# A change to a kernel

A Trainium2 kernel in raw Bass. Each change is traced through the code before it is run; then its result is given, and at the end why.

## The inputs

From the reference program:

~~~python
D_MODEL = 1024
BATCH = 1
SEQ = 256
DEPTH = 1
GRID_W = 64
CTX_LEN = 256
EPS = 1e-6
MLSTM_HEADS = 4
MLSTM_DH = 128
MLSTM_W = MLSTM_HEADS * MLSTM_DH
MLSTM_GATES = 2 * 2 * MLSTM_HEADS
MLSTM_CHUNK = 128
ATTN_Q_HEADS = 8
ATTN_KV_HEADS = 2
ATTN_GROUP = ATTN_Q_HEADS // ATTN_KV_HEADS
ATTN_DH = 64
ATTN_Q_W = ATTN_Q_HEADS * ATTN_DH
ATTN_KV_W = ATTN_KV_HEADS * ATTN_DH
WINDOW = 128
ATTN_BLOCK = 128
ROPE_BASE = 10000.0
ROPE_AXIS_FREQS = ATTN_DH // 4
N_BRANCH = 2
IN_SIZES = (MLSTM_W, MLSTM_W, MLSTM_W, MLSTM_W, MLSTM_GATES,
            ATTN_Q_W, ATTN_KV_W, ATTN_KV_W, N_BRANCH * D_MODEL)
D_IN = 4 * MLSTM_W + MLSTM_GATES + ATTN_Q_W + 2 * ATTN_KV_W + N_BRANCH * D_MODEL
PEER_HEADS = 8
PEER_N_KEYS = 128
PEER_N_EXPERTS = PEER_N_KEYS * PEER_N_KEYS
PEER_KEY_DIM = 256
PEER_HALF = PEER_KEY_DIM // 2
PEER_TOPK = 16
PEER_BLOCK = 128
D_MIX = D_MODEL
D_FOURIER = D_MIX // 4
FOURIER_GROUPS = 4
D_FG = D_FOURIER // FOURIER_GROUPS
HEAD_DIM = 64
CONV_WIDTH = 3
def setup_inputs(seed=0):
    out = dict(first_inputs(seed))
    for name, value in second_inputs(seed + 1).items():
        if name != "x":
            out[name + "_2"] = value
    return out
def setup_inputs(seed=0):
    import zlib
    import numpy as np
    out = dict(_drawn_inputs(seed))
    spreads = {}
    factors = {'mlstm_norm_g': 3.467,
     'attn_q_norm_g': 8.0,
     'attn_k_norm_g': 8.0,
     'attn_sink': 8.0,
     'norm1_2': 3.029,
     'norm2_2': 3.413,
     'rpb_2': 8.0,
     'b_rg_2': 64.0,
     'b_re_2': 8.0}
    for name, (base, spread) in spreads.items():
        noise = np.random.default_rng([zlib.crc32(name.encode()), seed]).standard_normal(out[name].shape)
        drawn = base * np.exp(spread * noise) if base else spread * noise
        out[name] = __import__('jax').numpy.asarray(drawn.astype(out[name].dtype))
    for name, factor in factors.items():
        out[name] = (out[name] * factor).astype(out[name].dtype)
    return out
~~~

## The kernel

This version passes the check below. Parts that the changes do not touch are left out, as marked.

~~~python
from contextlib import ExitStack
import numpy as np
# ... lines 3 to 8 stand in the diff
X = mybir.AxisListType.X
P = 128
D = 1024
KD = D // P
T = 256
NT = T // P
# ... lines 15 to 17 left out
SLAB = 4096
SLOTS = 4
# ... lines 20 to 22 left out
DH = 64
ATT_SCALE = float(DH) ** -0.5
UNITS = NT * AH
RH = 8
TOPK = 16
NKEY = 128
HALF_E1 = NKEY // 2
GROUP = 8
# ... lines 31 to 33 left out
QUAD = 4
ROOM = 32
QUADS = NE // QUAD
# ... lines 37 to 46 stand in the diff
S_PEER = S_QUERY + 4
HALF_SLABS = HALF_E1 // 4
S_K2 = S_PEER + 4 * HALF_SLABS
# ... lines 50 to 70 left out
for _name, _w in (("b_gates", 16), ("g_mlstm", 512), ("g_q", DH), ("g_k", DH), ("sink", AH),
                  ("b_router", NG + NE)):
# ... lines 73 to 78 stand in the diff
        def sb(name, n, dt=F32):
# ... lines 80 to 91 stand in the diff
        conds = sb("conds", KD * 2 * ROOM)
        mod = sb("mod", 2 * 6 * KD * 2)
        gain = sb("gain", KD)
        rstd = sb("rstd", T)
        stat = sb("stat", 4 * 2 * UNITS)
        small = sb("small", 640)
        pick = sb("pick", 3 * T)
        ps = ctx.enter_context(nc.psum_tensor("ps", [P, 8 * 512], F32))
        def bank(b, n=512, at=0):
            return ps[:, b * 512 + at:b * 512 + at + n]
# ... lines 102 to 104 left out
        def colv(name):
            o, w = COLS[name]
            return col[:, o:o + w]
# ... lines 108 to 110 left out
        def at(t, o, n):
            return t[:, o:o + n]
        ident, ones, iota = const("ident"), const("ones"), const("iota")
# ... lines 114 to 139 left out
        probsT = [at(big, 19052, 512), at(big, 19564, 512)]
# ... lines 141 to 148 left out
        sigG = scratch
# ... lines 150 to 165 stand in the diff
        vN2 = at(big, 2048, 2048)
# ... lines 167 to 212 left out
        slab_loaded = [sem(f"slab_loaded{i}") for i in range(SLOTS)]
# ... lines 214 to 217 left out
        ctx2_loaded = sem("ctx2_loaded")
# ... lines 219 to 222 left out
        mod_stored = sem("mod_stored")
# ... lines 224 to 228 left out
        norm_done = sem("norm_done")
        bank_filled = sem("bank_filled")
# ... lines 231 to 244 left out
        kT_stored = sem("kT_stored")
# ... lines 246 to 275 left out
        rscores_stored = sem("rscores_stored")
        top_ready = sem("top_ready")
# ... lines 278 to 282 left out
        oh2_ready = sem("oh2_ready")
# ... lines 284 to 290 stand in the diff
        conv_ready = sem("conv_ready")
# ... lines 292 to 297 left out
        adarow_stored = sem("adarow_stored")
# ... lines 299 to 318 left out
        dve_step = sem("dve_step")
# ... lines 320 to 325 stand in the diff
        @block.sync
        def _(sp):
            def load(n, slot, value):
                if value is not None:
                    sp.wait_ge(slab_used, value)
                sp.dma_start(slab[slot][:, :], w_stream[n]).then_inc(slab_loaded[slot], 16)
# ... lines 332 to 353 left out
        def _(pool):
            pool.wait_ge(pick_ready, NT)
            groups = T // GROUP
            for half in range(2):
                with pool.Fori(0, groups // 2) as g:
                    for s in range(2):
                        pool.wait_ge(oh1_ready, g * 2 + (half * groups + s + 1))
                        o1 = oh1[s].rearrange("p (m e) -> p m e", m=GROUP)
                        nc.gpsimd.tensor_tensor(
                            o1, o1, pick[:, bass.ds(g * (2 * GROUP) + (s * GROUP + 2 * T), GROUP)].unsqueeze(2)
                            .broadcast_to([P, GROUP, HALF_E1]), ALU.mult).then_inc(ohw_ready, 1)
        @block.scalar
        def _(act):
            steps = [0]
            def step(ins):
                steps[0] += 1
                ins.then_inc(act_step, 1)
                act.wait_ge(act_step, steps[0])
            act.dma_start(conds[:, :], cond).then_inc(cond_loaded, 16)
            for dst, src in ((cst, consts), (col, cols), (row, rows), (xT, x_t), (hcT, ctx_t)):
                act.dma_start(dst[:, :], src).then_inc(inputs_loaded, 16)
            act.wait_ge(cond_loaded, 16)
            nc.scalar.activation(conds[:, :], conds[:, :], ACT.Silu).then_inc(cond_ready, 1)
# ... lines 377 to 385 stand in the diff
                if shift is not None:
                    for k in range(KD):
                        act.wait_ge(norm_scaled, NORM_SCALED[i] + k + 1)
                        nc.scalar.activation(dst[:, k * T:(k + 1) * T], dst[:, k * T:(k + 1) * T],
                                             ACT.Identity, bias=shift(k)).then_inc(norm_done, 1)
            unit = [0]
            def empty(dst, func=ACT.Copy, scale=1.0, src=None):
                u = unit[0]
                unit[0] += 1
                act.wait_ge(bank_filled, u + 1)
# ... lines 396 to 403 left out
            for c in range(4):
                u = unit[0]
                unit[0] += 1
                act.wait_ge(bank_filled, u + 1)
                nc.scalar.activation(gat[:, c * 16:(c + 1) * 16], bank(u % 8, 16), ACT.Copy)
                nc.scalar.activation(akN[:, c * P:(c + 1) * P], bank(u % 8, P, 16), ACT.Copy)
                nc.scalar.activation(avN[:, c * P:(c + 1) * P], bank(u % 8, P, 16 + P),
                                     ACT.Copy).then_inc(bank_emptied, 1)
# ... lines 412 to 424 left out
            for c in range(2):
                act.wait_ge(kT_filled, c + 1)
# ... lines 427 to 436 stand in the diff
                    act.wait_ge(num_filled, n - 1)
                else:
                    act.wait_ge(cloc_filled, 6)
                nc.scalar.activation(pair[n % 2], bank(1 + n % 2), ACT.Copy).then_inc(smatT_stored, 1)
            act.wait_ge(hms_ready, 1)
            nc.scalar.activation(small[:, 512:520], small[:, 512:520], ACT.Sqrt).then_inc(hrstd_ready, 1)
            act.wait_ge(qkms_ready, 1)
            nc.scalar.activation(small[:, 520:544], small[:, 520:544], ACT.Sqrt).then_inc(qkrstd_ready, 1)
            def turned(n, dst):
                act.wait_ge(turn_filled, n + 1)
                nc.scalar.activation(dst, bank(n % 8), ACT.Copy).then_inc(turn_stored, 1)
# ... lines 448 to 480 left out
                turned(6 + n, aT[:, n * 512:(n + 1) * 512])
# ... lines 482 to 487 stand in the diff
                for b in range(4):
# ... lines 489 to 514 stand in the diff
            norm(3, hcT, lambda k: modc(1, 0, k, 1))
            norm(4, hT, lambda k: modc(1, 0, k, 0))
# ... lines 517 to 526 left out
            for n, dst in enumerate((tCS[:, 0:512], tCS[:, 512:1024], foT, catT[:, 0:512])):
                act.wait_ge(four_filled, n + 1)
                nc.scalar.activation(dst, bank(n % 2), ACT.Copy).then_inc(four_stored, 1)
# ... lines 530 to 543 left out
            with act.Fori(0, n_rounds) as r:
                with act.Fori(0, QUADS) as q:
# ... lines 546 to 553 left out
                    nc.scalar.activation(ye[:, 512:1024], bank(1), ACT.Copy).then_inc(ye_high, 1)
            norm(6, None, None)
            act.wait_ge(norm_done, NORM_DONE[6] + KD)
# ... lines 557 to 559 left out
        def _(pe):
            def weights(n, i=None):
                v = 16 * (n // SLOTS + 1)
                pe.wait_ge(slab_loaded[n % SLOTS], v if i is None else i * 16 + v)
                return slab[n % SLOTS]
# ... lines 565 to 567 left out
            def mm(*a, signal=None, **kw):
                ins = nc.tensor.matmul(*a, **kw)
                if signal is not None:
                    ins.then_inc(signal, 1)
                elif spent[0]:
                    ins.then_inc(slab_used, 1)
                    spent[0] = False
            def slab_done():
                assert not spent[0]
                spent[0] = True
            def chain(dst, pairs, signal=None):
                for k, (a, b) in enumerate(pairs):
                    last = k == len(pairs) - 1
# ... lines 581 to 609 stand in the diff
                pe.wait_ge(norm_sq, i + 1)
                chain(bank(b, T), [(ones, sq[:, k * T:(k + 1) * T]) for k in range(KD)], norm_sum)
# ... lines 612 to 623 left out
            def by_feature(h, w, j):
                return [(w[:, k, j * P:(j + 1) * P], h[:, k * T:(k + 1) * T]) for k in range(KD)]
            def k_view(n, width=512):
                return weights(n)[:, 0:KD * width].rearrange("p (k n) -> p k n", k=KD)
            pe.wait_ge(norm_done, 2 * KD)
# ... lines 629 to 660 left out
            for n in range(8):
                pe.wait_ge(diag_ready, n + 1)
# ... lines 663 to 668 stand in the diff
                    o = h * T + c * P
# ... lines 670 to 672 left out
            for n in range(6):
# ... lines 674 to 678 left out
                for h in range(HEADS):
# ... lines 680 to 685 stand in the diff
                pe.wait_ge(smat_ready, n + 1)
# ... lines 687 to 715 left out
            def attention(blk):
                first = blk * UNITS
                def keys(h):
                    if blk == 0:
                        kv, base = h // 4, h % 2
# ... lines 721 to 753 left out
                for u in range(first, first + UNITS):
                    turn_probs(u)
                    if u > first:
                        apply(u - 1)
# ... lines 758 to 764 stand in the diff
            pe.wait_ge(m_ready, 1)
            pe.wait_ge(head_stored, UNITS)
            for i, src in enumerate((hN, aN)):
# ... lines 768 to 790 left out
            pe.wait_ge(norm_done, 3 * KD)
# ... lines 792 to 798 left out
            for t in range(NT):
                for b in range(4):
                    for j in range(4):
                        hp = 4 * b + j
# ... lines 803 to 805 left out
            pe.wait_ge(rscores_stored, 8)
            zeros512 = cst[:, CONSTS["window"][0]:CONSTS["window"][0] + 512]
            pe.wait_ge(zeros_ready, 1)
            def open_sums():
                for b in range(4):
                    mm(bank(4 + b), ones, zeros512, start=True, stop=True)
            open_sums()
# ... lines 813 to 833 stand in the diff
                        pe.wait_ge(choice_ready, t + 1)
                        for i in range(3):
                            ins = nc.tensor.transpose(bank(t, P, i * P), choice[t][:, i * P:(i + 1) * P], ident)
                        ins.then_inc(choiceT_filled, 1)
                    pe.wait_ge(pick_ready, NT)
                def gates(g, s, half=half):
                    n = g * 2 + (half * groups + s)
                    pe.wait_ge(ohw_ready, n + 1)
                    pe.wait_ge(oh2_ready, n + 1)
# ... lines 843 to 850 stand in the diff
                with pe.Fori(1, groups // 2) as g:
# ... lines 852 to 871 stand in the diff
            pe.wait_ge(norm_done, 5 * KD)
            w = k_view(S_K2)
            for j in range(4):
                fill([(0, T, by_feature(hT, w, j)), (T, T, by_feature(hcT, w, j))])
# ... lines 876 to 936 left out
            with pe.Fori(0, n_rounds) as r:
                with pe.Fori(0, QUADS) as q:
# ... lines 939 to 949 left out
                    for b in range(2):
                        for s in range(4):
                            w = weights(S_MOE + 4 * b + s, ring).rearrange("p (e k n) -> p e k n", e=QUAD, k=2)
                            for k2 in range(2):
                                for e in range(QUAD):
                                    k = 2 * s + k2
                                    mm(ps[32 * e:32 * e + 32, b * 512:(b + 1) * 512],
                                       xg[:, k * P + e * ROOM:k * P + (e + 1) * ROOM], w[:, e, k2, :],
                                       start=k == 0, stop=k == KD - 1,
                                       signal=hidden_filled if (k, e) == (KD - 1, QUAD - 1) else None)
# ... lines 960 to 965 left out
                    for f in range(4):
                        w = weights(S_MOE + 8 + f, ring).rearrange("p (e n) -> p e n", e=QUAD)
                        for b in range(2):
                            for e in range(QUAD):
                                o = (3, 1)[b] * 512
                                mm(ps[32 * e:32 * e + 32, o:o + 512],
                                   heT[:, f * P + e * ROOM:f * P + (e + 1) * ROOM], w[:, e, b * 512:(b + 1) * 512],
                                   start=f == 0, stop=f == 3,
                                   signal=down_filled if (f, b, e) == (3, 1, QUAD - 1) else None)
# ... lines 975 to 980 left out
                    for c in range(KD):
                        mm(bank(4 + c // 2, T, (c % 2) * T), ye[:, c * P:(c + 1) * P], selT, start=False, stop=True,
                           skip_group_check=True, signal=scattered if c == KD - 1 else None)
# ... lines 984 to 986 left out
        def _(dve):
            V = nc.vector
            steps = [0]
            def step(ins):
                steps[0] += 1
                ins.then_inc(dve_step, 1)
                dve.wait_ge(dve_step, steps[0])
            dve.wait_ge(inputs_loaded, 16 * 5)
            def squares(i, src):
                sq = scratch[:, (i % 2) * 2048:(i % 2) * 2048 + 2048]
                V.tensor_tensor(sq, src[:, :], src[:, :], ALU.mult).then_inc(norm_sq, 1)
            def norm(i, src, dst, g, scale):
# ... lines 999 to 1008 left out
                for k in range(KD):
                    V.scalar_tensor_tensor(out=dst[:, k * T:(k + 1) * T], in0=src[:, k * T:(k + 1) * T],
                                           scalar=gain[:, k:k + 1], in1=rstd[:, :], op0=ALU.mult,
                                           op1=ALU.mult).then_inc(norm_scaled if scale is not None else norm_done, 1)
            squares(0, xT)
            squares(1, hcT)
# ... lines 1015 to 1028 stand in the diff
            L2 = small
            li, fg, soft, lf = L2[:, 0:32], L2[:, 32:64], L2[:, 64:96], L2[:, 96:128]
# ... lines 1031 to 1039 left out
            dve.wait_ge(norm_done, 2 * KD)
# ... lines 1041 to 1050 left out
            V.tensor_tensor(lf, lf, soft, ALU.subtract).then_inc(lf_ready, 1)
# ... lines 1052 to 1063 left out
            dve.wait_ge(bank_filled, UNITS_B1)
            for n in range(8):
# ... lines 1066 to 1070 left out
                ins = V.tensor_reduce(rmax[:, 4 * n:4 * n + 4], rowb, X, ALU.max)
                if p >= 2:
# ... lines 1073 to 1078 stand in the diff
            ex = lambda q: exin[:, 8 * q:8 * q + 8].rearrange("p (d h) -> p d h", d=2)
            eo = lambda q: exout[:, 8 * q:8 * q + 8].rearrange("p (d h) -> p d h", d=2)
# ... lines 1081 to 1099 left out
            for n in range(4):
                dd = h3(decay[:, n * 512:(n + 1) * 512])
                V.tensor_tensor(dd, dd, lmax[:, 4 * n:4 * n + 4].unsqueeze(2).broadcast_to([P, HEADS, P]),
                                ALU.subtract).then_inc(decay_in, 1)
# ... lines 1104 to 1117 left out
            for n in range(6):
# ... lines 1119 to 1123 left out
                src, dst = (state[0][d], state[0][d]) if p < 2 else (state[0][d], state[1][d])
                if p == 0:
                    V.tensor_tensor(dst, ps4(4), bc(new), ALU.mult).then_inc(cloc_used, 1)
                    dve.wait_ge(cloc_used, n + 1)
                else:
                    V.tensor_tensor(t1, ps4(4), bc(new), ALU.mult).then_inc(cloc_used, 1)
# ... lines 1130 to 1135 stand in the diff
                p, d = n // 2, n % 2
# ... lines 1137 to 1139 left out
            for n in range(4):
# ... lines 1141 to 1144 left out
                V.tensor_tensor(t1, t1, ps4(6), ALU.add).then_inc(num_used, 1)
# ... lines 1146 to 1152 left out
                dst = h3(hN[:, lc * 512:(lc + 1) * 512])
# ... lines 1154 to 1199 left out
            def attention(blk, dst):
# ... lines 1201 to 1221 left out
                def finish(u):
# ... lines 1223 to 1229 left out
                    half = (h // 4 if blk == 0 else h % 2) * DH
# ... lines 1231 to 1244 left out
            dve.wait_ge(bank_emptied, UNITS_B1)
            for b in range(4):
# ... lines 1247 to 1249 left out
                V.tensor_tensor(merged[:, o:o + 512], tmpm[0], tmpm[1], ALU.add).then_inc(merged_ready, 1)
                dve.wait_ge(merged_ready, b + 1)
            def residual(block_, part, base, src=0):
                for j in range(KD):
                    if src == 0:
                        dve.wait_ge(y_filled, base + 1 + j // 4)
                    x = xT[:, j * T:(j + 1) * T]
                    V.scalar_tensor_tensor(out=x, in0=bank(src + j // 2, T, (j % 2) * T), scalar=modc(block_, part, j),
                                           in1=x, op0=ALU.mult, op1=ALU.add).then_inc(x_updated, 1)
# ... lines 1259 to 1263 left out
            def top16(src, val, idx):
                step(V.max(val[:, 0:8], src))
                step(V.max_index(idx[:, 0:8], val[:, 0:8], src))
                step(V.match_replace(src, val[:, 0:8], src, BIG_NEG))
                step(V.max(val[:, 8:16], src))
                step(V.max_index(idx[:, 8:16], val[:, 8:16], src))
            s3 = top1.rearrange("p (h q a) -> p h q a", h=RH, q=2)
            i3 = idx1.rearrange("p (h q a) -> p h q a", h=RH, q=2)
# ... lines 1272 to 1294 stand in the diff
                    step(V.tensor_tensor(big3(tmpr), big3(tmpr), i3[:, :, q, :].unsqueeze(2).broadcast_to(shape), ALU.mult))
                    step(V.tensor_reduce(choice[t][:, q * P:(q + 1) * P], tmpr.rearrange("p (n a) -> p n a", a=TOPK),
# ... lines 1297 to 1302 stand in the diff
                step(V.tensor_reduce(zsum[:, 0:RH], cv, X, ALU.add))
                step(V.reciprocal(zsum[:, 0:RH], zsum[:, 0:RH]))
                V.tensor_tensor(cv, cv, zsum[:, 0:RH].unsqueeze(2).broadcast_to([P, RH, TOPK]),
                                ALU.mult).then_inc(choice_ready, 1)
                dve.wait_ge(choice_ready, t + 1)
            dve.wait_ge(pick_ready, NT)
# ... lines 1309 to 1314 stand in the diff
                        dve.wait_ge(gate_filled, n - 1)
                    o = g * (2 * GROUP) + s * GROUP
                    V.tensor_tensor(oh1[s].rearrange("p (m e) -> p m e", m=GROUP),
                                    iota[:, half * HALF_E1:(half + 1) * HALF_E1].unsqueeze(1)
# ... lines 1319 to 1325 left out
                def weigh(g, s, half=half):
# ... lines 1327 to 1329 left out
                    V.tensor_tensor(w, bank(s).rearrange("p (m e) -> p m e", m=GROUP), w, ALU.mult).then_inc(weight_ready, 1)
                for s in range(2):
                    one_hots(0, s)
                dve.wait_ge(gelu_ready, (half + 1) * 2 * HALF_SLABS)
                with dve.Fori(1, groups // 2) as g:
                    for s in range(2):
                        weigh(g - 1, s)
# ... lines 1337 to 1342 stand in the diff
            dve.wait_ge(ctx2_loaded, 16)
            squares(3, hcT)
# ... lines 1345 to 1351 left out
            dve.wait_ge(bank_emptied, UNITS_B1 + UNITS_Q + UNITS_B2)
# ... lines 1353 to 1440 left out
def constants():
    f = np.float32
    c = np.zeros((P, N_CONST), f)
    def put(name, a):
        o, w = CONSTS[name]
        c[:, o:o + w] = np.asarray(a, f).reshape(P, w)
# ... lines 1447 to 1477 left out
def kernel(**inputs):
# ... lines 1479 to 1483 left out
    slabs = np.zeros((N_SLABS, P, SLAB), np.float32)
    def put(n, w):
        w = by_rows(w).reshape(P, -1)
# ... lines 1487 to 1493 stand in the diff
    put(S_V, w[:, 1024:1536])
    put(S_O, w[:, 1536:2048])
    put(S_GKV, np.concatenate([w[:, 2048:2064], w[:, 2576:2832]], axis=1))
    put(S_AQ, w[:, 2064:2576])
    for s in range(4):
        put(S_MG + s, w[:, 2832 + s * 512:2832 + (s + 1) * 512])
        put(S_QUERY + s, a["peer_w_query"][0][:, s * 512:(s + 1) * 512])
    put(S_BM, a["w_branch_m"][0])
    put(S_BA, a["w_branch_a"][0])
# ... lines 1503 to 1509 stand in the diff
        slabs[s0:s0 + HALF_SLABS] = u[half * HALF_SLABS:(half + 1) * HALF_SLABS]
        slabs[s0 + HALF_SLABS:s0 + 2 * HALF_SLABS] = v[half * HALF_SLABS:(half + 1) * HALF_SLABS]
# ... lines 1512 to 1553 left out
    args = [nc.dram_tensor(k, v.shape, mybir.dt.from_np(v.dtype), kind="ExternalInput").ap() for k, v in arrays.items()]
    args.append(nc.dram_tensor("out", (P, KD * T), F32, kind="ExternalOutput").ap())
# ... lines 1556 to 1559 left out
~~~

## The check

Each version is built for the chip and then run in the instruction-level simulator with its race detector on. The run must end, and the outputs must be finite and agree with the reference within bounds. A version can fail by a data race, a semaphore race, a deadlock, NaN or inf, wrong values, a read of memory that it has not written, or a refusal by the build. The simulator fills memory that was never written with NaN and refuses most reads of bytes that still belong to an earlier tile. The race detector takes semaphore waits and drains, with what follows from them, as order. Queue order serves between TensorE's matmuls and transposes, except in the row-tile case below; on another engine it does not order a compute instruction's write after an earlier compute instruction's read, whatever the distance. It also counts as data races, when nothing orders them, two engines on one PSUM bank and 32-partition quadrant, reads included; two matmuls from different row tiles of one tiling mode into one bank and quadrant; and two Pool instructions in which different Q7 cores both read or both write the same 16 partitions, the cores being counted from each operand's start partition. A wait on an engine's compute instruction covers its earlier compute instructions. Most reads of SBUF or PSUM bytes last written under another tensor's name are refused, padding included.

## Change 1, to the kernel above

~~~diff
--- before.py
+++ after.py
@@ -3,6 +3,7 @@
 import concourse.bass as bass
 from concourse import mybir
 F32 = mybir.dt.float32
+F32R = mybir.dt.float32r
 U32 = mybir.dt.uint32
 ALU = mybir.AluOpType
 ACT = mybir.ActivationFunctionType
@@ -37,10 +38,11 @@
 MAX_ROUNDS = T // ROOM
 Q_SLABS = 12
 ADA_SLABS = 6 * D // 512
+ADA_FIRST = 4
 S_ADA = 0
-S_K, S_V, S_GKV, S_Q, S_AQ, S_O, S_MG = (ADA_SLABS + i for i in range(7))
+S_K, S_V, S_GKV, S_Q, S_AQ, S_O, S_MG = (ADA_FIRST + i for i in range(7))
 S_ADA2 = S_MG + 4
-S_BM = S_ADA2 + ADA_SLABS
+S_BM = S_ADA2 + 2 * ADA_SLABS - ADA_FIRST
 S_BA = S_BM + 1
 S_OUT = S_BA + 1
 S_QUERY = S_OUT + 2
@@ -73,6 +75,8 @@
     ROWS[_name] = (_n, _w)
     _n += _w
 N_ROW = _n
+def ada_slab(n):
+    return S_ADA + n if n < ADA_FIRST else S_ADA2 + n - ADA_FIRST
 def two_block_kernel(nc, w_stream, cond, x_t, ctx_t, ctx2_t, consts, cols, rows, sub_keys, rpb,
                      w_four, w_router, out):
     with ExitStack() as ctx:
@@ -80,12 +84,21 @@
             return ctx.enter_context(nc.sbuf_tensor(name, [P, n], dt))
         def sem(name):
             return ctx.enter_context(nc.semaphore(name))
-        slab = [sb(f"slab{i}", SLAB) for i in range(SLOTS)]
-        big = sb("big", 20080)
+        def placed(name, n, dt=F32):
+            o = -(-nc.sbuf_base // 32) * 32
+            return sb(name, n, dt), o
+        def over(name, n, offset):
+            return nc.alloc_sbuf_tensor_at(name, [P, n], F32R, offset=offset)
+        slab, slab_lo = [], []
+        for i in range(SLOTS):
+            t, o = placed(f"slab{i}", SLAB)
+            slab.append(t)
+            slab_lo.append(over(f"slab_lo{i}", SLAB, o))
+        big, o_big = placed("big", 20080)
         scratch = sb("scratch", 4096)
         xT = sb("xT", KD * T)
-        hT = sb("hT", KD * T)
-        hcT = sb("hcT", KD * T)
+        hT, o_hT = placed("hT", KD * T)
+        hcT, o_hcT = placed("hcT", KD * T)
         cst = sb("cst", N_CONST)
         col = sb("col", N_COL)
         row = sb("row", N_ROW)
@@ -150,16 +163,22 @@
         qTr = at(big, 0, 4096)
         subk = at(big, 4096, 2048)
         sc = [at(scratch, 0, 2048), at(scratch, 2048, 2048)]
-        cand = hcT
-        tmpr = at(big, 16384, 2048)
-        top1 = at(big, 18432, 256)
-        idx1 = at(big, 18688, 256)
-        top2 = at(big, 18944, 128)
-        pos = at(big, 19072, 128)
-        posa = at(big, 19200, 128)
-        choice = [at(big, 19328, 384), at(small, 0, 384)]
-        zsum = at(big, 19712, 16)
+        R0 = 12288
+        tmpr = at(big, R0, 2048)
+        top1 = at(big, R0 + 2048, 256)
+        idx1 = at(big, R0 + 2304, 256)
+        top2 = at(big, R0 + 2560, 128)
+        pos = at(big, R0 + 2688, 128)
+        posa = at(big, R0 + 2816, 128)
+        choice = [at(conds, 0, 384), at(small, 0, 384)]
+        zsum = at(conds, 384, 16)
         gate = at(big, 0, HALF_E1 * T)
+        CHUNK = 1024
+        h_hi = over("h_hi", KD * T, o_hcT)
+        h_lo = over("h_lo", KD * T, o_hT)
+        w_hi = [over(f"w_hi{i}", CHUNK, o_big + 4 * (16384 + i * CHUNK)) for i in range(2)]
+        g_hi = [over(f"g_hi{i}", T, o_big + 4 * (18432 + i * T)) for i in range(2)]
+        g_lo = [over(f"g_lo{i}", T, o_big + 4 * (18944 + i * T)) for i in range(2)]
         oh2 = [at(scratch, 0, 1024), at(scratch, 1024, 1024)]
         oh1 = [at(scratch, 2048, 512), at(scratch, 2560, 512)]
         kT2 = at(big, 0, 2048)
@@ -284,7 +303,13 @@
         ohw_ready = sem("ohw_ready")
         gate_filled = sem("gate_filled")
         gate_stored = sem("gate_stored")
-        act_filled = sem("act_filled")
+        h_hi_ready = sem("h_hi_ready")
+        h_lo_ready = sem("h_lo_ready")
+        hi_ready = sem("hi_ready")
+        lo_ready = sem("lo_ready")
+        ghi_ready = sem("ghi_ready")
+        glo_ready = sem("glo_ready")
+        chunk_used = sem("chunk_used")
         gelu_ready = sem("gelu_ready")
         weight_ready = sem("weight_ready")
         peer_half = sem("peer_half")
@@ -320,6 +345,7 @@
         act_step = sem("act_step")
         pool_step = sem("pool_step")
         block = ctx.enter_context(nc.Block())
+        CHUNKS = 4 * HALF_SLABS
         UNITS_B1 = 4 + 4 + 4 + 2 + 2 + 2 + 8
         UNITS_Q = 8
         UNITS_B2 = 14
@@ -377,9 +403,8 @@
             def ada_row(n, buf):
                 act.wait_ge(adarow_filled, n + 1)
                 nc.scalar.activation(buf, bank(6), ACT.Copy).then_inc(adarow_stored, 1)
-            with act.Fori(0, ADA_SLABS // 4) as i:
-                for s in range(4):
-                    ada_row(i * 4 + s, big[:, 0:512])
+            for n in range(ADA_FIRST):
+                ada_row(n, big[:, 0:512])
             def norm(i, dst, shift):
                 act.wait_ge(norm_inv, i + 1)
                 nc.scalar.activation(rstd[:, :], rstd[:, :], ACT.Sqrt).then_inc(norm_rstd, 1)
@@ -427,10 +452,14 @@
                 nc.scalar.activation(
                     kTl.rearrange("p (h t) -> p h t", h=HEADS)[:, :, c * P:(c + 1) * P],
                     bank(6 + c).rearrange("p (h t) -> p h t", h=HEADS), ACT.Copy).then_inc(kT_stored, 1)
+            for n in range(ADA_FIRST, ADA_FIRST + 4):
+                ada_row(n, probsT[0])
             act.wait_ge(exps_in, 1)
             nc.scalar.activation(small[:, 400:504], small[:, 296:400], ACT.Exp).then_inc(exps_out, 1)
             act.wait_ge(decay_in, 4)
             nc.scalar.activation(decay[:, :], decay[:, :], ACT.Exp).then_inc(decay_out, 1)
+            for n in range(ADA_FIRST + 4, ADA_SLABS):
+                ada_row(n, probsT[0])
             for n in range(4):
                 act.wait_ge(smatT_filled, n + 1)
                 if n >= 2:
@@ -482,6 +511,8 @@
             act.wait_ge(y_filled, 2)
             act.dma_start(subk, sub_keys).then_inc(subk_loaded, 16)
             norm(2, hT, lambda k: modc(0, 3, k, 0))
+            act.wait_ge(norm_done, 3 * KD)
+            nc.scalar.activation(h_hi[:, :], hT[:, :], ACT.Copy).then_inc(h_hi_ready, 1)
             for c in range(8):
                 empty(qTr[:, c * 512:(c + 1) * 512])
             for t in range(NT):
@@ -489,26 +520,67 @@
                     act.wait_ge(rscores_filled, t * 4 + b + 1)
                     nc.scalar.activation(sc[t][:, b * 512:(b + 1) * 512], bank(4 * t + b),
                                          ACT.Copy).then_inc(rscores_stored, 1)
+            def high(q, i=0):
+                n = S_PEER + q // 4
+                act.wait_ge(slab_loaded[n % SLOTS], i * 16 + 16 * (n // SLOTS + 1))
+                if not (isinstance(i, int) and q < 2):
+                    act.wait_ge(chunk_used, i * 16 + (q - 1))
+                nc.scalar.activation(w_hi[q % 2][:, :], slab[n % SLOTS][:, (q % 4) * CHUNK:(q % 4 + 1) * CHUNK],
+                                     ACT.Copy).then_inc(hi_ready, 1)
             def activations(half):
-                if half:
-                    act.wait_ge(peer_half, half)
-                base = half * 2 * HALF_SLABS
-                with act.Fori(0, HALF_SLABS // 4) as i:
-                    for s in range(8):
-                        act.wait_ge(act_filled, i * 8 + (base + s + 1))
-                        nc.scalar.activation(gate[:, bass.ds(i * (16 * T) + s * 512, 512)], bank(s % 4),
-                                             ACT.Gelu_apprx_tanh).then_inc(gelu_ready, 1)
+                q0 = 2 * half * CHUNKS
+                def turn_(i):
+                    for p in range(8):
+                        high(q0 + 2 * p + 2, i)
+                        high(q0 + 2 * p + 3, i)
+                        act.wait_ge(chunk_used, i * 16 + (q0 + 2 * p + 2))
+                        if half:
+                            act.wait_ge(peer_half, half)
+                        nc.scalar.activation(gate[:, bass.ds(i * (16 * T) + p * 512, 512)] if not isinstance(i, int)
+                                             else gate[:, i * 16 * T + p * 512:i * 16 * T + (p + 1) * 512],
+                                             bank(p % 4), ACT.Gelu_apprx_tanh).then_inc(gelu_ready, 1)
+                if half == 0:
+                    high(0)
+                    high(1)
+                with act.Fori(0, CHUNKS // 16 - 1) as i:
+                    turn_(i)
+                if half == 0:
+                    act.wait_ge(top_ready, NT)
+                turn_(CHUNKS // 16 - 1)
+            def weights_high(half):
+                q0 = (2 * half + 1) * CHUNKS
+                act.wait_ge(weight_ready, (half + 1) * (T // GROUP))
+                def weight_high(q, i=0):
+                    o = (q - q0) * T
+                    src = gate[:, bass.ds(i * (16 * T) + o, T)] if not isinstance(i, int) else \
+                        gate[:, i * 16 * T + o:i * 16 * T + o + T]
+                    act.wait_ge(chunk_used, i * 16 + (q - 1))
+                    nc.scalar.activation(g_hi[q % 2][:, :], src, ACT.Copy).then_inc(ghi_ready, 1)
+                weight_high(q0)
+                weight_high(q0 + 1)
+                last = CHUNKS // 16 - 1
+                with act.Fori(0, last) as i:
+                    for j in range(2, 18):
+                        high(q0 + j, i)
+                        weight_high(q0 + j, i)
+                for j in range(2, 18):
+                    if half == 0 or j < 16:
+                        high(q0 + j, last)
+                    if j < 16:
+                        weight_high(q0 + j, last)
             activations(0)
             act.wait_ge(top_ready, NT)
             for t in range(NT):
                 nc.scalar.activation(choice[t][:, 256:384], choice[t][:, 256:384], ACT.Exp).then_inc(texp_ready, 1)
-            act.dma_start(hcT[:, :], ctx2_t).then_inc(ctx2_loaded, 16)
             pview = pick.rearrange("p (i m) -> p i m", i=3)
             for t in range(NT):
                 act.wait_ge(choiceT_filled, t + 1)
                 nc.scalar.activation(pview[:, :, t * P:(t + 1) * P], bank(t, 384).rearrange("p (i m) -> p i m", i=3),
                                      ACT.Copy).then_inc(pick_ready, 1)
+            weights_high(0)
             activations(1)
+            act.dma_start(hcT[:, :], ctx2_t).then_inc(ctx2_loaded, 16)
+            weights_high(1)
             act.wait_ge(peer_half, 2)
             for dst, src in ((bias2, rpb), (wf, w_four), (wr, w_router)):
                 act.dma_start(dst, src).then_inc(small2_loaded, 16)
@@ -581,29 +653,23 @@
                     mm(dst, a, b, start=k == 0, stop=last, signal=signal if last else None)
             pe.wait_ge(cond_ready, 1)
             cnd = conds.rearrange("p (k m c) -> p k m c", k=KD, m=2)
-            def ada(n, buf, base=0):
-                w = weights(n if n < ADA_SLABS else S_ADA2 + n - ADA_SLABS, base).rearrange("p (k n) -> p k n", k=KD)
+            def ada(n, buf):
+                w = weights(ada_slab(n)).rearrange("p (k n) -> p k n", k=KD)
                 for k in range(KD):
                     j = k % 4
                     mm(ps[32 * j:32 * j + 32, 6 * 512:7 * 512], cnd[:, k, n // ADA_SLABS, :], w[:, k, :],
                        start=k < 4, stop=k >= 4, signal=adarow_filled if k == KD - 1 else None)
                 slab_done()
-                at_ = n if base is None else base * 4 + n
-                pe.wait_ge(adarow_stored, at_ + 1)
+                pe.wait_ge(adarow_stored, n + 1)
                 if n:
-                    pe.wait_ge(mod_stored, at_)
+                    pe.wait_ge(mod_stored, n)
                 for j in range(4):
                     mm(bank(7, 2, 2 * j), buf[:, j * P:(j + 1) * P], const("pairs"), start=True, stop=True,
                        signal=mod_filled if j == 3 else None)
             pe.wait_ge(inputs_loaded, 16 * 5)
-            for s in range(4):
-                ada(s, big[:, 0:512], None)
-            with pe.Fori(1, ADA_SLABS // 4) as i:
-                for s in range(4):
-                    if s == 0:
-                        pe.wait_ge(mod_stored, i * 4)
-                    ada(s, big[:, 0:512], i)
-            pe.wait_ge(mod_stored, ADA_SLABS)
+            for n in range(ADA_FIRST):
+                ada(n, big[:, 0:512])
+            pe.wait_ge(mod_stored, ADA_FIRST)
             def norm(i):
                 b = 6 + i % 2
                 sq = scratch[:, (i % 2) * 2048:(i % 2) * 2048 + 2048]
@@ -663,6 +729,10 @@
                 if n >= 2:
                     pe.wait_ge(rrow_used, n - 1)
                 nc.tensor.matmul(bank(1 + n % 2), ones, pair[n % 2], start=True, stop=True).then_inc(rrow_filled, 1)
+                if n == 0:
+                    pe.wait_ge(kT_stored, 2)
+                if n % 2:
+                    ada(ADA_FIRST + n // 2, probsT[0])
             for c in range(2):
                 pe.wait_ge(kT_stored, c + 1)
                 for h in range(HEADS):
@@ -680,6 +750,9 @@
                     ins = nc.tensor.matmul(ps[:, 4 * 512 + h * 256:4 * 512 + h * 256 + 129],
                                            pair[n % 2][:, h * P:(h + 1) * P], vA[:, c, h, :], start=True, stop=True)
                 ins.then_inc(cloc_filled, 1)
+                if 1 <= n <= 4:
+                    ada(ADA_FIRST + 3 + n, probsT[0])
+            pe.wait_ge(mod_stored, ADA_SLABS)
             for n in range(4):
                 p, d = n // 2, n % 2
                 lc = (p, p ^ 1)[d]
@@ -758,7 +831,7 @@
                     if u + 2 < first + UNITS:
                         scores(u + 2)
                     if blk == 0 and u < ADA_SLABS:
-                        ada(ADA_SLABS + u, hcT[:, 0:512], None)
+                        ada(ADA_SLABS + u, hcT[:, 0:512])
                 apply(first + UNITS - 1)
             pe.wait_ge(turn_stored, 4)
             attention(0)
@@ -813,21 +886,30 @@
             groups = T // GROUP
             for half in range(2):
                 base = S_PEER + half * 2 * HALF_SLABS
-                ubase = half * 2 * HALF_SLABS
-                def activations(i, s, half=half, base=base, ubase=ubase):
-                    w = weights(base + s, i).rearrange("p (k n) -> p k n", k=KD)
-                    for b in range(2):
-                        u = i * 8 + (ubase + 2 * s + b)
-                        if not (isinstance(i, int) and half == 0 and 2 * s + b < 4):
-                            pe.wait_ge(gelu_ready, u - 3)
-                        for j in range(2):
-                            chain(bank((2 * s + b) % 4, T, j * T), by_feature(hT, w, 2 * b + j), act_filled if j else None)
-                    slab_done()
-                for s in range(4):
-                    activations(0, s)
+                def split_product(dst, q, o, high, low, start, i=None, **kw):
+                    n = S_PEER + q // 4
+                    wl = slab_lo[n % SLOTS][:, (q % 4) * CHUNK + o:(q % 4) * CHUNK + o + P]
+                    wh = w_hi[q % 2][:, o:o + P]
+                    mm(dst, wh, high, start=start, stop=False, **kw)
+                    mm(dst, wh, low, start=False, stop=False, **kw)
+                    return wl, high
+                def activations(i, q0=4 * (base - S_PEER), half=half):
+                    for j in range(16):
+                        q = q0 + j
+                        pe.wait_ge(lo_ready, i * 16 + (q + 1))
+                        if j % 2 == 0 and not (isinstance(i, int) and half == 0 and j < 8):
+                            pe.wait_ge(gelu_ready, i * 8 + (half * CHUNKS // 2 + j // 2 - 3))
+                        dst = bank((j // 2) % 4, T, (j % 2) * T)
+                        for k in range(KD):
+                            hk = slice(k * T, (k + 1) * T)
+                            wl, hh = split_product(dst, q, k * P, h_hi[:, hk], h_lo[:, hk], k == 0)
+                            mm(dst, wl, hh, start=False, stop=k == KD - 1, signal=chunk_used if k == KD - 1 else None)
+                        if j % 4 == 3:
+                            slab_done()
+                pe.wait_ge(h_lo_ready, 1)
+                activations(0)
                 with pe.Fori(1, HALF_SLABS // 4) as i:
-                    for s in range(4):
-                        activations(i, s)
+                    activations(i)
                 pe.wait_ge(gelu_ready, (half + 1) * 2 * HALF_SLABS)
                 if half == 0:
                     for t in range(NT):
@@ -843,8 +925,9 @@
                     if not (isinstance(g, int) and half == 0):
                         pe.wait_ge(weight_ready, n - 1)
                     for m in range(GROUP):
-                        mm(bank(s, HALF_E1, m * HALF_E1), oh2[s][:, m * P:(m + 1) * P],
-                           oh1[s][:, m * HALF_E1:(m + 1) * HALF_E1], start=True, stop=True,
+                        n2 = min(2, GROUP - m) * HALF_E1
+                        mm(bank(s, n2, m * HALF_E1), oh2[s][:, m * P:(m + 1) * P],
+                           oh1[s][:, m * HALF_E1:m * HALF_E1 + n2], start=True, stop=True,
                            signal=gate_filled if m == GROUP - 1 else None)
                 for s in range(2):
                     gates(0, s)
@@ -852,20 +935,22 @@
                     for s in range(2):
                         gates(g, s)
                 pe.wait_ge(weight_ready, (half + 1) * groups)
-                base = S_PEER + (2 * half + 1) * HALF_SLABS
-                def combine(i, s, base=base):
-                    w = weights(base + s, i).rearrange("p (e n) -> p e n", e=4)
-                    for e in range(4):
+                def combine(i, q0=(2 * half + 1) * CHUNKS):
+                    for j in range(16):
+                        q = q0 + j
+                        pe.wait_ge(lo_ready, i * 16 + (q + 1))
+                        pe.wait_ge(glo_ready, i * 16 + (half * CHUNKS + j + 1))
                         for c in range(KD):
-                            mm(bank(4 + c // 2, T, (c % 2) * T), w[:, e, c * P:(c + 1) * P],
-                               gate[:, bass.ds(i * (16 * T) + (4 * s + e) * T, T)],
-                               start=False, stop=True, skip_group_check=True)
-                    slab_done()
-                for s in range(4):
-                    combine(0, s)
+                            dst = bank(4 + c // 2, T, (c % 2) * T)
+                            wl, gh = split_product(dst, q, c * P, g_hi[q % 2][:, :], g_lo[q % 2][:, :], False,
+                                                   skip_group_check=True)
+                            mm(dst, wl, gh, start=False, stop=True, skip_group_check=True,
+                               signal=chunk_used if c == KD - 1 else None)
+                        if j % 4 == 3:
+                            slab_done()
+                combine(0)
                 with pe.Fori(1, HALF_SLABS // 4) as i:
-                    for s in range(4):
-                        combine(i, s)
+                    combine(i)
                 mm(bank(0, P), ones, ident, start=True, stop=True, signal=peer_half)
             norm(3)
             norm(4)
@@ -1015,14 +1100,12 @@
             md = mod.rearrange("p (n c) -> p n c", c=2)
             def ada(n):
                 dve.wait_ge(mod_filled, n + 1)
-                V.tensor_tensor(md[:, bass.ds(n * 4, 4), :] if not isinstance(n, int) else md[:, 4 * n:4 * n + 4, :],
-                                bank(7, 8).rearrange("p (j c) -> p j c", c=2),
-                                (colv("b_ada")[:, bass.ds(n * 4, 4)] if not isinstance(n, int)
-                                 else colv("b_ada")[:, 4 * n:4 * n + 4]).unsqueeze(2).broadcast_to([P, 4, 2]),
+                V.tensor_tensor(md[:, 4 * n:4 * n + 4, :], bank(7, 8).rearrange("p (j c) -> p j c", c=2),
+                                colv("b_ada")[:, 4 * n:4 * n + 4].unsqueeze(2).broadcast_to([P, 4, 2]),
                                 ALU.add).then_inc(mod_stored, 1)
-            with dve.Fori(0, ADA_SLABS) as n:
+            for n in range(ADA_FIRST):
                 ada(n)
-            dve.wait_ge(mod_stored, ADA_SLABS)
+            dve.wait_ge(mod_stored, ADA_FIRST)
             norm(0, xT, hT, colv("g_mix"), modp(0, 1, 0))
             dve.wait_ge(norm_scaled, KD)
             norm(1, hcT, hcT, colv("g_mix"), modp(0, 1, 1))
@@ -1073,6 +1156,8 @@
                     dst = h3(decay[:, (2 * d + p - 2) * 512:(2 * d + p - 1) * 512])
                     ins = V.tensor_tensor(dst, rowb, const(f"seen{d}").unsqueeze(1).broadcast_to([P, HEADS, P]), ALU.add)
                 ins.then_inc(rrow_used, 1)
+                if n % 2:
+                    ada(ADA_FIRST + n // 2)
             dve.wait_ge(rrow_used, 8)
             for n in range(4):
                 ins = V.tensor_reduce(lmax[:, 4 * n:4 * n + 4], h3(decay[:, n * 512:(n + 1) * 512]), X, ALU.max)
@@ -1130,6 +1215,8 @@
                     step(V.tensor_tensor(dst, src, bc(old), ALU.mult))
                     dve.wait_ge(cloc_used, n + 1)
                     step(V.tensor_tensor(dst, dst, t1, ALU.add))
+                if 1 <= n <= 4:
+                    ada(ADA_FIRST + 3 + n)
             dve.wait_ge(decay_out, 1)
             dve.wait_ge(qk_filled, 2)
             for n in range(4):
@@ -1272,23 +1359,24 @@
             big3 = lambda t: t.rearrange("p (h a b) -> p h a b", h=RH, a=TOPK)
             shape = [P, RH, TOPK, TOPK]
             tv = top2.rearrange("p (h k) -> p h k", h=RH)
-            for t in range(NT):
-                dve.wait_ge(rscores_stored, 4 * (t + 1))
-                for hp in range(2 * RH):
+            i16 = iota[:, 0:TOPK].unsqueeze(1).broadcast_to([P, RH * TOPK, TOPK])
+            def choose(t, h):
+                for q in range(2):
+                    hp = 2 * h + q
                     top16(sc[t][:, hp * P:(hp + 1) * P], top1[:, hp * TOPK:(hp + 1) * TOPK],
                           idx1.bitcast(U32)[:, hp * TOPK:(hp + 1) * TOPK])
+                cand = sc[t][:, h * 256:(h + 1) * 256]
+                step(V.tensor_tensor(cand.rearrange("p (a b) -> p a b", a=TOPK),
+                                     s3[:, h, 0, :].unsqueeze(2).broadcast_to([P, TOPK, TOPK]),
+                                     s3[:, h, 1, :].unsqueeze(1).broadcast_to([P, TOPK, TOPK]), ALU.add))
+                top16(cand, top2[:, h * TOPK:(h + 1) * TOPK], pos.bitcast(U32)[:, h * TOPK:(h + 1) * TOPK])
+            def look_up(t):
                 step(V.tensor_copy(idx1, idx1.bitcast(U32)))
-                step(V.tensor_tensor(big3(cand), s3[:, :, 0, :].unsqueeze(3).broadcast_to(shape),
-                                     s3[:, :, 1, :].unsqueeze(2).broadcast_to(shape), ALU.add))
-                for h in range(RH):
-                    top16(cand[:, h * 256:(h + 1) * 256], top2[:, h * TOPK:(h + 1) * TOPK],
-                          pos.bitcast(U32)[:, h * TOPK:(h + 1) * TOPK])
                 cv = choice[t][:, 256:384].rearrange("p (h k) -> p h k", h=RH)
                 step(V.tensor_scalar(posa.bitcast(U32), pos.bitcast(U32), 4, None, ALU.logical_shift_right))
                 step(V.tensor_scalar(pos.bitcast(U32), pos.bitcast(U32), 15, None, ALU.bitwise_and))
                 step(V.tensor_copy(posa, posa.bitcast(U32)))
                 step(V.tensor_copy(pos, pos.bitcast(U32)))
-                i16 = iota[:, 0:TOPK].unsqueeze(1).broadcast_to([P, RH * TOPK, TOPK])
                 for q, pf in ((0, posa), (1, pos)):
                     step(V.tensor_tensor(tmpr.rearrange("p (n a) -> p n a", a=TOPK),
                                          pf.unsqueeze(2).broadcast_to([P, RH * TOPK, TOPK]), i16, ALU.is_equal))
@@ -1297,6 +1385,24 @@
                                          X, ALU.add))
                 V.tensor_tensor(cv, tv, tv[:, :, 0:1].broadcast_to([P, RH, TOPK]), ALU.subtract).then_inc(top_ready, 1)
                 dve.wait_ge(top_ready, t + 1)
+            dve.wait_ge(h_hi_ready, 1)
+            dve.wait_ge(bank_filled, UNITS_B1 + UNITS_Q)
+            V.tensor_tensor(h_lo[:, :], hT[:, :], h_hi[:, :].bitcast(F32), ALU.subtract).then_inc(h_lo_ready, 1)
+            def low(q, i=0):
+                n = S_PEER + q // 4
+                o = (q % 4) * CHUNK
+                dve.wait_ge(hi_ready, i * 16 + (q + 1))
+                V.tensor_tensor(slab_lo[n % SLOTS][:, o:o + CHUNK], slab[n % SLOTS][:, o:o + CHUNK],
+                                w_hi[q % 2][:, :].bitcast(F32), ALU.subtract).then_inc(lo_ready, 1)
+            for n in range(HALF_SLABS):
+                t, h = n // RH, n % RH
+                for j in range(4):
+                    low(4 * n + j)
+                if h == 0:
+                    dve.wait_ge(rscores_stored, 4 * (t + 1))
+                choose(t, h)
+                if h == RH - 1:
+                    look_up(t)
             for t in range(NT):
                 cv = choice[t][:, 256:384].rearrange("p (h k) -> p h k", h=RH)
                 dve.wait_ge(texp_ready, t + 1)
@@ -1309,6 +1415,10 @@
             groups = T // GROUP
             gview = gate.rearrange("p (e m) -> p m e", m=T)
             for half in range(2):
+                if half:
+                    with dve.Fori(0, CHUNKS // 16) as i:
+                        for j in range(16):
+                            low(2 * CHUNKS + j, i)
                 def one_hots(g, s, half=half):
                     n = g * 2 + (half * groups + s)
                     if not (isinstance(g, int) and half == 0):
@@ -1337,6 +1447,13 @@
                         one_hots(g, s)
                 for s in range(2):
                     weigh(groups // 2 - 1, s)
+                with dve.Fori(0, CHUNKS // 16) as i:
+                    for j in range(16):
+                        q = (2 * half + 1) * CHUNKS + j
+                        low(q, i)
+                        dve.wait_ge(ghi_ready, i * 16 + (half * CHUNKS + j + 1))
+                        V.tensor_tensor(g_lo[q % 2][:, :], gate[:, bass.ds(i * (16 * T) + j * T, T)],
+                                        g_hi[q % 2][:, :].bitcast(F32), ALU.subtract).then_inc(glo_ready, 1)
             dve.wait_ge(peer_half, 2)
             residual(0, 5, 0, src=4)
             dve.wait_ge(x_updated, 2 * KD)
@@ -1487,7 +1604,7 @@
         slabs[n, :, :w.shape[1]] = w
     for m, name in enumerate(("w_ada", "w_ada_2")):
         for s in range(ADA_SLABS):
-            put((S_ADA, S_ADA2)[m] + s, a[name][0][:, s * 512:(s + 1) * 512])
+            put(ada_slab(m * ADA_SLABS + s), a[name][0][:, s * 512:(s + 1) * 512])
     w = a["w_in"][0]
     put(S_Q, w[:, 0:512])
     put(S_K, w[:, 512:1024])
@@ -1503,7 +1620,7 @@
     for s in range(2):
         put(S_OUT + s, a["w_out"][0][:, s * 512:(s + 1) * 512])
         put(S_OUT2 + s, a["w_out_2"][0][:, s * 512:(s + 1) * 512])
-    u = a["peer_u"][0].reshape(2 * HALF_SLABS, 512, KD, P).transpose(0, 3, 2, 1).reshape(2 * HALF_SLABS, P, SLAB)
+    u = a["peer_u"][0].reshape(2 * HALF_SLABS, 512, KD, P).reshape(2 * HALF_SLABS, 4, P, KD, P).transpose(0, 4, 1, 3, 2).reshape(2 * HALF_SLABS, P, SLAB)
     v = a["peer_v"][0].reshape(2 * HALF_SLABS, 4, P, D).transpose(0, 2, 1, 3).reshape(2 * HALF_SLABS, P, SLAB)
     for half in range(2):
         s0 = S_PEER + 2 * half * HALF_SLABS
~~~

### Trace

1. The diff, hunk by hunk.
- Imports: adds `F32R`.
- Slab numbers: `ADA_FIRST = 4`, `S_K..S_MG` start at 4, `S_ADA2 = S_MG + 4`, new `S_BM`, and `ada_slab`.
- Allocation: `placed` and `over`; `slab_lo` over each slab; offsets kept for big, hT and hcT.
- PEER buffers: tmpr, top1, idx1, top2, pos and posa move to `R0 = 12288`; `choice[0]` and zsum move to conds; h_hi is over hcT, h_lo over hT, and w_hi, g_hi, g_lo over big 16384..19456.
- Semaphores: `act_filled` goes; h_hi_ready, h_lo_ready, hi_ready, lo_ready, ghi_ready, glo_ready and chunk_used come. `CHUNKS = 4 * HALF_SLABS`.
- ACT: ada rows are split into 4, 4 and 4; h_hi copy; `high`, `turn_`, `weights_high`; the ctx2 DMA moves later.
- PE: ada becomes straight-line, banks 6 and 7, inside the mLSTM loops; split products; gate matmuls up to 128 wide; combine by chunk.
- DVE: ada pieces, `choose` and `look_up`, `low`, h_lo, g_lo.
- Host: `ada_slab` placement, and peer_u reordered.

2. Slab numbering. S_K..S_O are 4..9 and S_MG is 10..13. S_ADA2 = 14, so ada 4..23 takes slabs 14..33, and S_BM = 14 + 24 - 4 = 34. The old value was 12 + 10 + 12 = 34. Everything later keeps its number, and the consumption order on PE (first four ada, then projections, then ada 4..11, then ada 12..23 in attention) matches it.

3. Is the modulation ready early enough? Slabs 0..3 give mod columns 0..31, which are parts 0 and 1 of block 0. `norm(0...)` and `norm(1...)` use `modp(0, 1, ...)` after `dve.wait_ge(mod_stored, ADA_FIRST)`. Part 2 onward is stored in the DVE stream before attention. This holds.

4. Ada inside the rrow loop. PE at n = 1 runs ada(4): bank 6, then waits adarow_stored 5. ACT has passed kT_stored and sits in `for n in range(ADA_FIRST, ADA_FIRST + 4)`. PE then waits mod_stored 4, already met, fills bank 7, and DVE stores after its rrow n = 1 step. Banks 6 and 7 held kT, and `if n == 0: pe.wait_ge(kT_stored, 2)` frees them. For ada(7) at n = 7, mod_stored 7 comes from DVE at n = 5. No cycle appears in the printed lines. The filling of diag_ready and the use of probsT[0]'s bytes at that time are left out.

5. Ada inside the cloc loop. n = 1..4 gives ada 8..11. ACT reaches those rows after decay_in 4, which DVE signals before its cloc loop. `pe.wait_ge(mod_stored, ADA_SLABS)` then precedes num's use of bank 6. This is in order.

6. Names over shared bytes. h_hi is written by ACT after `norm_done, 3 * KD`; it is read by DVE and PE under its own name. h_lo overwrites hT only after h_hi_ready and `bank_filled, UNITS_B1 + UNITS_Q`, so the query projection has read hT. slab_lo is written by DVE in place; PE reads it as slab_lo, and the next DMA rewrites the whole slab. hcT is refilled by DMA after activations(1), whose last wait covers the last activation chunk. These names are consistent.

7. Now the first PEER half. HALF_SLABS = 64 // 4 = 16, CHUNKS = 64 and NT = 2. ACT starts with `high(0)` and `high(1)`: hi_ready = 2. The loop `act.Fori(0, CHUNKS // 16 - 1)` has trips i = 0, 1, 2.
- Trip 0: p = 0 does high 2 and 3, waits chunk_used 2, and stores gelu pair 0; p = 7 does high 16 and 17. hi_ready = 18.
- Trip 1 ends with high 33: hi_ready = 34.
- Trip 2 ends with p = 7, offsets 16 and 17 plus 32, so chunks 48 and 49: hi_ready = 50. Its last gelu waits chunk_used 48.

8. What holds ACT next? `if half == 0: act.wait_ge(top_ready, NT)` stands before `turn_(CHUNKS // 16 - 1)`. The wait protects tmpr, top1 and the rest at big 12288..15232, since turn 3 writes gate columns 12288 upward. So ACT stops with hi_ready = 50 until top_ready = 2.

9. Can DVE reach top_ready = 2? Its loop is `for n in range(HALF_SLABS)`, with `low(4 * n + j)` for four j ahead of `choose(t, h)`, and `look_up(t)` only when `h == RH - 1`.
- n = 0: low 0..3, then waits rscores_stored 4 and does choose(0, 0). low(2) needs hi_ready 3, and ACT's high(2) needs chunk_used 1, which PE gives after lo_ready 1. Fine.
- n = 7: low 28..31, choose(0, 7), look_up(0): top_ready = 1.
- n = 11: low 44..47, hi_ready 48 is available.
- n = 12: low(48) needs hi_ready 49 and low(49) needs 50, both reachable. low(50) executes `dve.wait_ge(hi_ready, i * 16 + (q + 1))` with q = 50, so it needs 51.
The 51st increment is `high(50)`, the p = 0 item of turn_(3), behind ACT's wait. top_ready = 2 comes from look_up(1) at n = 15, behind low(50)..low(63).

10. Could anything else raise either semaphore? hi_ready is incremented only in `high`, on ACT. top_ready is incremented only in look_up, on DVE, and t = 0 and t = 1 give one each. ACT and DVE take their streams in order. PE cannot help: it can finish chunks 48 and 49, then waits lo_ready 51. The cycle is ACT on top_ready 2, DVE on hi_ready 51, on every schedule.

11. Remaining places. `weights_high(0)` ends with high up to q = 129, matching the start of activations(1) at 130. In half 1 there is no top_ready wait. The widened gate matmul writes 64 columns that the next m overwrites with start=True, on the same queue, and the last m is 64 wide. oh1's neighbouring 64 columns are already written. F32R operands are paired with F32R in split_product; 256-column outputs stay within a bank. ScalarE and VectorE writes of the new tensors go to SBUF. The Trainium skill gives no rule against them there.

12. Weighing. No build fault or earlier race shows in the printed lines, though the hidden life of probsT[0] during mLSTM leaves a little room for one. The certain fault is the cycle in steps 8 to 10: ACT prepares only 50 high chunks before waiting for routing to end, while DVE needs 64 to end it. The forecast is that the run stops in the first PEER half with ACT, DVE, PE and then the slab loads all waiting.

Verdict before the run: it deadlocks (chance of passing: 3 in 100).

### Result

The version deadlocked.

~~~text
DeadlockException: Deadlock detected!
simulate(): machine quiescent with 17 timeline(s) still parked — deadlock:
  core 0 I-10523: parked on SemWait { wait: SyncWait { sync_type: semaphore, id: 104, ant_name: Some("slab_used"), wait_mode: sem_ge_reg, wait_value: None, wait_reg: Some("SP_tmp_93") }, receive_overhead_ns: 0 }
  core 0 I-243: parked on SemWait { wait: SyncWait { sync_type: semaphore, id: 171, ant_name: Some("pick_ready"), wait_mode: sem_ge_imm, wait_value: Some(2), wait_reg: None }, receive_overhead_ns: 8 }
  core 0 I-3863: parked on SemWait { wait: SyncWait { sync_type: semaphore, id: 180, ant_name: Some("lo_ready"), wait_mode: sem_ge_reg, wait_value: None, wait_reg: Some("PE_tmp_3859") }, receive_overhead_ns: 12 }
  core 0 I-815: parked on SemWait { wait: SyncWait { sync_type: semaphore, id: 167, ant_name: Some("top_ready"), wait_mode: sem_ge_imm, wait_value: Some(2), wait_reg: None }, receive_overhead_ns: 4 }
  core 0 I-9103: parked on SemWait { wait: SyncWait { sync_type: semaphore, id: 179, ant_name: Some("hi_ready"), wait_mode: sem_ge_imm, wait_value: Some(51), wait_reg: None }, receive_overhead_ns: 7 }
[cut]
~~~

## Trying a fix

Steps 8 to 10 found this fault. The message's `top_ready` wait for 2 is ACT's before its last `turn_`, and `hi_ready` 51 is DVE's in `low(50)`. PE's `lo_ready`, Pool's `pick_ready` 2 and SP's `slab_used` waits follow; the list is cut. Routing must finish using at most 50 chunks.

~~~diff
--- before.py
+++ after.py
@@ -1397,6 +1397,6 @@
             for n in range(HALF_SLABS):
                 t, h = n // RH, n % RH
-                for j in range(4):
-                    low(4 * n + j)
+                for j in range(3):
+                    low(3 * n + j)
                 if h == 0:
                     dve.wait_ge(rscores_stored, 4 * (t + 1))
@@ -1404,4 +1404,6 @@
                 if h == RH - 1:
                     look_up(t)
+            for q in range(3 * HALF_SLABS, CHUNKS):
+                low(q)
             for t in range(NT):
                 cv = choice[t][:, 256:384].rearrange("p (h k) -> p h k", h=RH)
~~~

Three chunks per choice make 48 before `look_up(1)`, within the 50 that ACT prepares, and its gelu wait for `chunk_used` 48 is met. After `top_ready` 2, `low(48)` to `low(63)` alternate with ACT and PE, so the total stays 64. The guard on big 12288 upward stays. The second half has no such cycle. The remaining risk is a race or stale name in left-out code, such as the life of `probsT[0]`, or a numerical error that the deadlock hid. Chance of passing: 77 in 100.

The patched version passed the check.

The run confirms that routing now ends before chunk 50 is needed and that no hidden fault follows in the check; the patched version was not run on a chip. It cures the cycle, keeping all 64 chunks, the split products and the table guard. Given up: chunks 48 to 63 are no longer interleaved with routing on DVE. The second half's `low` loop needs no such mend.

## Why change 1 failed

The deciding rule comes from the code: each engine's waits stand in program order, and `hi_ready` and `top_ready` each have one producer engine. Before the change the routing tables lay from big 16384 upward, past gate's 16384 columns, and the first half's activations did not wait for DVE's routing stream. A chip would hang too (not run); the Trainium skill's page on debugging hangs lists unsatisfiable semaphore waits as a cause.

The trace in hindsight. The forecast was right: steps 8 to 10 decided it, and they hold. Step 2's "matches it" rests partly on left-out projection lines, and steps 4 and 12 left open the life of the `probsT[0]` bytes during the mLSTM. The failing run got past that part with no report there, and the patched version, which keeps those lines, passed, so the checker has no objection; that settles nothing about the chip. What step 11 says of `weights_high`, the gate matmuls and the second half was not reached in the failing run. The patched version ran those parts unchanged and passed.

To carry over. When a change feeds one engine's work from another through counted semaphores and adds a wait to protect reused memory, count how many increments the waiting engine has issued before that wait, and compare with what the other engine needs before it can meet it.
